# A change to a kernel

A Trainium2 kernel in raw Bass. Each change is traced through the code before it is run; then its result is given, and at the end why.

## The inputs

From the reference program:

~~~python
D_MODEL = 1024
BATCH = 1
SEQ = 256
DEPTH = 2
MLA_HEADS = 8
MLA_Q_LORA = 256
MLA_KV_LORA = 128
MLA_NOPE = 64
MLA_ROPE = 32
MLA_V = 64
MLA_WIDTH = MLA_HEADS * MLA_V
DIFF_HEADS = 4
DIFF_HEAD_DIM = 64
DIFF_WIDTH = DIFF_HEADS * 2 * DIFF_HEAD_DIM
DIFF_ROT = DIFF_HEAD_DIM // 4
ROPE_THETA = 500000.0
Q_BLOCK = 128
DEEPNORM_ALPHA = (2 * DEPTH) ** 0.25
DEEPNORM_BETA = (8 * DEPTH) ** -0.25
LN_EPS = 1e-5
RMS_EPS = 1e-6
IN_SPLITS = (MLA_Q_LORA, MLA_KV_LORA, MLA_ROPE, MLA_WIDTH,
             DIFF_WIDTH, DIFF_WIDTH, DIFF_WIDTH, DIFF_WIDTH, 2 * D_MODEL)
IN_COLS = sum(IN_SPLITS)
GRID_W = 64
CTX_LEN = 256
N_MIXERS = 2
N_HEADS = 16
N_KV_HEADS = 4
HEAD_DIM = 64
GROUP = N_HEADS // N_KV_HEADS
Q_WIDTH = N_HEADS * HEAD_DIM
KV_WIDTH = N_KV_HEADS * HEAD_DIM
WINDOW = 128
BLOCK = 128
SPAN = BLOCK + 2 * WINDOW
ROPE_BASE = 10000.0
AXIS_DIM = HEAD_DIM // 2
FOURIER_GROUPS = 4
FOURIER_GROUP_CH = D_MODEL // FOURIER_GROUPS
D_FF = 2816
N_MOD = 9
NEG_INF = -1e30
def setup_inputs(seed=0):
    out = dict(first_inputs(seed))
    for name, value in second_inputs(seed + 1).items():
        if name != "x":
            out[name + "_2"] = value
    return out
def setup_inputs(seed=0):
    import zlib
    import numpy as np
    out = dict(_drawn_inputs(seed))
    spreads = {}
    factors = {'g_q': 8.0,
     'w_q_up': 3.138,
     'g_kv': 8.0,
     'w_kv_up': 2.707,
     'diff_lambda': 3.002,
     'g_diff': 8.0,
     'w_branch_a': 2.687,
     'b_merge': 8.0,
     'mod_b_2': 4.091,
     'attn_bqkv_2': 8.0,
     'attn_sink_2': 8.0}
    for name, (base, spread) in spreads.items():
        noise = np.random.default_rng([zlib.crc32(name.encode()), seed]).standard_normal(out[name].shape)
        drawn = base * np.exp(spread * noise) if base else spread * noise
        out[name] = __import__('jax').numpy.asarray(drawn.astype(out[name].dtype))
    for name, factor in factors.items():
        out[name] = (out[name] * factor).astype(out[name].dtype)
    return out
~~~

## The kernel

This version passes the check below. Parts that the changes do not touch are left out, as marked.

~~~python
import math
from contextlib import ExitStack, contextmanager
import numpy as np
import concourse.bass as bass
from concourse import mybir
F32 = mybir.dt.float32
F32R = mybir.dt.float32r
ACT = mybir.ActivationFunctionType
ALU = mybir.AluOpType
AX = mybir.AxisListType
P = 128
TOK = 256
NT = TOK // P
D = 1024
KD = D // P
LAYERS = 2
Q_LORA, KV_LORA, ROPE = 256, 128, 32
HEADS, NOPE, DV = 8, 64, 64
QK = NOPE + ROPE
DHEADS, DD = 4, 64
DROT = DD // 4
LOW = Q_LORA + KV_LORA + ROPE
WIDE = 4608
GATE_A, Q_D, K_D, V_D, GATE_B, GATES = 0, 512, 1024, 1536, 2048, 2560
# ... lines 25 to 39 left out
MOD_COLS = N_MOD * KD
MOD_CHUNKS = N_MOD * D // 512
CTX_CHUNKS = 5 * D // 512 // LAYERS
FGROUPS, FCH = 4, 256
RAW_SLOTS = 4
PIECE = 1024
LOAD = 2 * PIECE
# ... lines 47 to 52 stand in the diff
SCORE = ["score0", "score1"]
BANKS = ACC + TURN + SCORE
DIFF_BANKS = [SCORE, ACC[2:]]
C_LAT, C_CTX, G_Q, G_KV, G_DIFF, N_SMALL = 0, KD, 2 * KD, 2 * KD + 4, 2 * KD + 6, 2 * KD + 8
class Counts:
    def __init__(self):
        self.value, self.steps = {}, {}
    def next(self, name, n=1):
        self.value[name] = self.value.get(name, 0) + n
        self.steps[name] = self.steps.get(name, 0) + n
        return self.value[name]
# ... lines 64 to 66 left out
    def loop(self, eng, times, per):
        before, steps = dict(self.value), dict(self.steps)
        with eng.Fori(0, times) as turn:
            for name, n in per.items():
                self.value[name] = before.get(name, 0) + turn * n
            yield turn
            made = {k: v - steps.get(k, 0) for k, v in self.steps.items() if v != steps.get(k, 0)}
            assert made == {k: v for k, v in per.items() if v}, f"the loop's body makes {made}, not {per}"
# ... lines 75 to 81 stand in the diff
            return scope[0].enter_context(nc.sbuf_tensor(name, shape, dt))
        def sem(name):
            return ctx.enter_context(nc.semaphore(name))
        bank = {b: ctx.enter_context(nc.psum_tensor(b, [P, 512], F32)) for b in BANKS}
        raw = sb("raw", [P, RAW_SLOTS, LOAD])
        w_hi = sb("w_hi", [P, SPLIT_SLOTS, PIECE], F32R)
        w_lo = sb("w_lo", [P, SPLIT_SLOTS, PIECE], F32R)
        x = sb("x", [P, NT, D])
        xT_hi = sb("xT_hi", [P, KD, TOK], F32R)
        xT_lo = sb("xT_lo", [P, KD, TOK], F32R)
# ... lines 92 to 101 left out
        mod_ctx = sb("mod_ctx", [P, MOD_COLS])
# ... lines 103 to 126 left out
        wide = sb("wide", [P, NT, WIDE])
        work = sb("work", [P, 3072])
        v_a = sb("v_a", [P, NT, HEADS * DV])
        qkT = sb("qkT", [P, 2 * HEADS, TOK])
# ... lines 131 to 134 left out
        low_sq = sb("low_sq", [P, 4])
# ... lines 136 to 140 left out
        diff_sq = sb("diff_sq", [P, DHEADS * NT])
# ... lines 142 to 144 left out
        k_a = work[:, 1536:3072].rearrange("p (t h n) -> p t h n", t=NT, h=HEADS)
        probs = work[:, 0:2048].rearrange("p (s n) -> p s n", s=4)
        probsT = work[:, 2048:3072].rearrange("p (s k q) -> p s k q", s=2, k=NT)
        lam_rows = work[:, 0:LAYERS * 4 * DD]
        lam_prod = work[:, 512:512 + LAYERS * 2 * DD].rearrange("p (a d) -> p a d", d=DD)
# ... lines 150 to 156 stand in the diff
        gate_row = sb("gate_row", [P, D])
        turned_more = sb("turned_more", [P, 2, 512])
        gate_diag = sb("gate_diag", [P, KD, P])
        gated = sb("gated", [P, NT, D])
# ... lines 161 to 193 left out
        moved = {b: sem(b + "_moved") for b in BANKS}
        raw_in = [sem(f"raw_in{s}") for s in range(RAW_SLOTS)]
        hi_ready = sem("hi_ready")
        lo_ready = sem("lo_ready")
        piece_done = sem("piece_done")
# ... lines 199 to 204 left out
        bias_in = sem("bias_in")
# ... lines 206 to 213 left out
        low_std = sem("low_std")
# ... lines 215 to 221 left out
        gates_ready = sem("gates_ready")
# ... lines 223 to 226 left out
        diff_std = sem("diff_std")
# ... lines 228 to 247 left out
        def _(sp):
            c = Counts()
            slot_at = [0]
            sp.dma_start(x[:], a["x"][0].rearrange("(t p) d -> p t d", p=P)).then_inc(x_in, 16)
            sp.dma_start(ident[:], a["ident"]).then_inc(x_in, 16)
            sp.dma_start(lam_rows, a["diff_lambda"].rearrange("l a d -> (l a d)").partition_broadcast(P)).then_inc(small_in, 16)
            sp.dma_start(sink[:], a["attn_sink_2"][0].partition_broadcast(P)).then_inc(small_in, 16)
# ... lines 255 to 260 left out
            ):
                sp.dma_start(small_rows[at:at + n, :], src).then_inc(small_in, 16)
            sp.dma_start(modb_rows, a["mod_b_2"].rearrange("l (v p) -> v l p", p=P)).then_inc(small_in, 16)
            def slot():
                slot_at[0] += 1
                sp.wait_ge(lo_ready, 2 * c.next("load"))
                return (slot_at[0] - 1) % RAW_SLOTS
            def load(view, src):
                s = slot()
                dst = view(raw[:, s, :])
                half = dst.shape[1] // 2
                for rows in (slice(0, half), slice(half, 2 * half)):
                    sp.dma_start(dst[:, rows, :], src[:, rows, :]).then_inc(raw_in[s], 16)
            def halves(src, n=512):
                for k in (0, 4):
                    load(lambda r: r.rearrange("p (k n) -> p k n", k=4)[:, :, 0:n], src[:, k:k + 4, :])
            w_in = a["w_in"].rearrange("l (k p) n -> l p k n", p=P)
# ... lines 278 to 281 left out
            w_out = a["w_out"].rearrange("l (k p) n -> l p k n", p=P)
            two = lambda n: lambda r: r.rearrange("p (h n) -> p h n", h=2)[:, :, 0:n]
            four = lambda r: r.rearrange("p (k n) -> p k n", k=4)
# ... lines 285 to 297 stand in the diff
                for n in range(2):
                    halves(w_out[l, :, :, n * 512:n * 512 + 512])
# ... lines 300 to 302 left out
            def ffn(l, j):
                def up(at):
                    for k in (0, 4):
                        s = slot()
                        dst = raw[:, s, :].rearrange("p (k h n) -> p k h n", k=4, h=2)
                        for h in range(2):
                            sp.dma_start(dst[:, :, h, :], w_up[l, j, :, k:k + 4, h, at]).then_inc(raw_in[s], 16)
# ... lines 310 to 333 left out
            sp.wait_ge(x_ready, 2 + 2 * LAYERS + 2 * 6)
            sp.dma_start(out[0].rearrange("(t p) d -> p t d", p=P), x[:]).then_inc(out_done, 16)
            sp.wait_ge(out_done, 16)
        @block.gpsimd
        def _(pool):
# ... lines 339 to 342 left out
            def mod_load(l, at):
                for i in range(4):
                    s = i % MOD_RING
                    pool.wait_ge(mod_step, 2 * c.next("mod load"))
                    pool.dma_start(mod_raw[:, s, :, :], w_mod[l, :, 2 * i:2 * i + 2, at]).then_inc(mod_in[s], 16)
            def mods_of(l, j):
                with c.loop(pool, 6, {"mod load": 4}) as i:
                    mod_load(l, bass.ds(i * 512 + j * (6 * 512), 512))
            def norm_rows(gamma, beta):
                pool.dma_start(ln_rows[:, 0, :], gamma.partition_broadcast(P)).then_inc(ln_in, 16)
# ... lines 353 to 364 stand in the diff
            norm_rows(a["ln_g_2"][0, 0], a["ln_b_2"][0, 0])
            mods_of(0, 2)
            mods_of(1, 0)
            pool.wait_ge(ctx_ready, 2)
            pool.dma_start(qkv_bias[:], a["attn_bqkv_2"][0].partition_broadcast(P)).then_inc(att_in, 16)
# ... lines 370 to 385 left out
        def _(pe):
            c = Counts()
            piece_at, turn_at = [0], [0]
            def piece():
                pe.wait_ge(lo_ready, c.next("piece") + RAW_PIECES)
                piece_at[0] += 1
                return (piece_at[0] - 1) % SPLIT_SLOTS
            def take(b):
                pe.wait_ge(moved[b], c.next(b))
                return bank[b]
# ... lines 396 to 403 left out
            def product(dst, xh, xl, wh, wl, start, stop):
                nc.tensor.matmul(dst, xh, wh, start=start, stop=False)
                nc.tensor.matmul(dst, xh, wl, start=False, stop=False)
                return nc.tensor.matmul(dst, xl, wh, start=False, stop=stop)
# ... lines 408 to 419 left out
            def project(banks, pieces, k0=0, n=512, after=None, xh=xT_hi, xl=xT_lo):
                dst = [take(b) for b in banks]
                for i in range(pieces):
# ... lines 423 to 432 left out
                    m.then_inc(piece_done, 1)
            def mod_sum(ctx_too):
                pe.wait_ge(mod_step, c.next("mod", 8) + 2 * MOD_RING)
                dst = take("score1")
                for i, acc in enumerate((acc_lat, acc_ctx) if ctx_too else (acc_lat,)):
                    for j in range(4):
                        m = nc.tensor.matmul(dst[:, 4 * i + j:4 * i + j + 1], acc[:, 1, j * P:j * P + P], ones[:, 0:1],
                                             start=True, stop=True)
                m.then_inc(full["score1"], 1)
# ... lines 442 to 444 left out
            dst = take(b)
            for l in range(LAYERS):
                m = nc.tensor.transpose(dst[:, l * MOD_COLS:(l + 1) * MOD_COLS], modb_rows[:, l, :],
                                        ident[0:MOD_COLS, 0:MOD_COLS])
            m.then_inc(full[b], 1)
# ... lines 450 to 467 stand in the diff
                    dst = take(b)
                    for i, f in enumerate(tiles):
# ... lines 470 to 475 left out
                for k in range(2):
                    for half in range(2):
# ... lines 478 to 481 left out
                        m.then_inc(piece_done, 1)
                dst = [take(b) for b in ACC]
                for n in range(4):
# ... lines 485 to 489 left out
                    m.then_inc(piece_done, 1)
# ... lines 491 to 525 left out
                def values(h, turned_in, v, width):
                    landed(turned_in)
                    b = ACC[h % 2]
                    dst = take(b)
                    for t in range(NT):
                        for kt in range(NT):
                            m = nc.tensor.matmul(dst[:, t * width:(t + 1) * width], probsT[:, h % 2, kt, t * P:t * P + P],
                                                 v(kt), start=kt == 0, stop=kt == NT - 1)
# ... lines 534 to 544 stand in the diff
                        head_values(h - 1)
                def diff_scores(h):
                    for m_ in range(2):
                        b = DIFF_BANKS[h % 2][m_]
                        dst = take(b)
# ... lines 550 to 557 left out
                diff_values = lambda h: values(h, turned_in[h], lambda kt: wide[:, kt, V_D + h * P:V_D + h * P + P], P)
                for h in range(DHEADS):
                    pe.wait_ge(diff_probs, c.next("probs"))
                    turned_in[h] = turn_probs(probs[:, h % 2 * 2, :])
                    if h + 2 < DHEADS:
                        diff_scores(h + 2)
# ... lines 564 to 569 stand in the diff
                             else wide[:, t, GATE_B + (k - 4) * P:GATE_B + (k - 4) * P + P])
                for n in range(2):
                    project(ACC[0:2], 2, k0=0, after=after)
# ... lines 573 to 578 left out
            def gate_rows():
                pe.wait_ge(diag_ready, c.next("diag"))
                for n in range(2):
                    b = SCORE[n]
                    nc.tensor.matmul(take(b)[:], ones[:], gate_diag[:, 4 * n:4 * n + 4, :], start=True, stop=True).then_inc(full[b], 1)
            def ffn(after, mods, then=None):
# ... lines 585 to 596 left out
                per = {"piece": 8, "acc0": 1, "acc1": 1, "acc2": 1, "acc3": 1, "turn0": 1, "turn1": 1,
# ... lines 598 to 614 left out
                for k in range(KF - 2):
# ... lines 616 to 621 left out
                    down(k, s, 1).then_inc(piece_done, 1)
                pe.wait_ge(moved[last], last_at)
                slots = [piece(), piece()]
                for n in range(2):
                    for k, s in zip((KF - 2, KF - 1), slots):
                        m = down(k, s, n)
                        if n:
                            m.then_inc(piece_done, 1)
# ... lines 630 to 729 left out
        def _(act):
            c = Counts()
            split_at, turn_at = [0], [0]
            def split(n=1):
                for _ in range(n):
                    i = split_at[0]
                    split_at[0] += 1
                    s = i // 2 % RAW_SLOTS
# ... lines 738 to 744 stand in the diff
                return bank[b]
            def products(n):
                act.wait_ge(piece_done, c.next("piece", n) + SPLIT_SLOTS)
            def step(i):
                i.then_inc(act_step, 1)
                act.wait_ge(act_step, c.next("step"))
# ... lines 751 to 760 left out
            def turn_by_feature(g, scales, place):
                src = filled(turn_bank(g))
                for i, (scale, shift) in enumerate(scales):
                    at = slice(i * TOK, i * TOK + TOK)
# ... lines 765 to 774 left out
            nc.scalar.activation(silu_c[:], cols[:, 0:2 * KD], ACT.Silu).then_inc(moved[b], 1)
# ... lines 776 to 780 left out
            def norm_root(x=x):
                for t in range(NT):
                    act.wait_ge(mean_ready, c.next("mean"))
                    step(nc.scalar.activation(squares[:, t, :], x[:, t, :], ACT.Square, bias=neg_mean[:, t:t + 1],
                                              accum_out=square_sum[:, t:t + 1]))
# ... lines 786 to 792 stand in the diff
                c.next("score1", 4)
                def chunk(banks, dst):
                    split(4)
                    products(4)
                    for t in range(NT):
                        d = dst(t)
                        nc.scalar.activation(d, bank[banks[t]][:, 0:d.shape[-1]], ACT.Copy).then_inc(moved[banks[t]], 1)
# ... lines 800 to 802 left out
                act.wait_ge(moved["acc3"], c.next("acc3 moved") + 1)
                for t in range(NT):
                    nc.scalar.activation(work[:, t * 512:t * 512 + Q_LORA], low[:, t, 0:Q_LORA], ACT.Square,
                                         accum_out=low_sq[:, t:t + 1])
                    m = nc.scalar.activation(work[:, t * 512 + Q_LORA:t * 512 + 384], low[:, t, Q_LORA:Q_LORA + KV_LORA], ACT.Square,
                                             accum_out=low_sq[:, 2 + t:3 + t])
                m.then_inc(low_sq_ready, 1)
# ... lines 810 to 817 stand in the diff
                products(4)
                for half in range(2):
                    for t in range(NT):
                        b = ACC[2 * half + t]
                        nc.scalar.activation(q_a[:, t, half * 384:half * 384 + 384], bank[b][:, 0:384], ACT.Copy).then_inc(moved[b], 1)
                split(4)
                products(4)
                for half in range(2):
                    for t in range(NT):
                        b = ACC[2 * half + t]
                        kv = bank[b][:].rearrange("p (h n) -> p h n", n=NOPE + DV)
                        nc.scalar.activation(k_a[:, t, 4 * half:4 * half + 4, 0:NOPE], kv[:, :, 0:NOPE], ACT.Copy).then_inc(kv_moved, 1)
# ... lines 830 to 837 stand in the diff
                for u in range(12):
                    b = next_turn()
                    if u % 2 == 0:
                        dst, width = (qkT[0:QK, 2 * u:2 * u + 2, :], QK) if u < 8 else (qkdT[:, 2 * (u - 8):2 * (u - 8) + 2, :], P)
# ... lines 842 to 844 left out
                def exps(b, p, h, m_, scale):
                    c.next(b)
                    for t in range(NT):
                        m = nc.scalar.activation(p[:, t * TOK:t * TOK + TOK], bank[b][:, t * TOK:t * TOK + TOK], ACT.Exp,
                                                 bias=neg_max[:, h, 2 * m_ + t:2 * m_ + t + 1], scale=scale,
                                                 accum_out=row_sum[:, h, 2 * m_ + t:2 * m_ + t + 1])
                    m.then_inc(moved[b], 1)
                for h in range(HEADS):
                    c.next(ACC[h % 2])
# ... lines 854 to 862 stand in the diff
                        exps(DIFF_BANKS[h % 2][m_], probs[:, h % 2 * 2 + m_, :], h, m_, DIFF_SCALE)
                def diff_squares(h):
                    src = filled(ACC[h % 2])
                    for t in range(NT):
                        m = nc.scalar.activation(turned[:, h % 2, t * P:t * P + P], src[:, t * P:t * P + P], ACT.Square,
                                                 accum_out=diff_sq[:, NT * h + t:NT * h + t + 1])
                    m.then_inc(diff_sq_ready, 1)
                diff_exps(0)
                diff_exps(1)
                for h in range(DHEADS):
# ... lines 873 to 878 stand in the diff
                nc.scalar.preload_act_table(ACT.Sqrt)
                inverse_root(diff_var, "diff_var", diff_inv[:], diff_std)
                turn_plain(xT_hi, range(2))
# ... lines 882 to 893 left out
            def turn_modulated(mod, j):
                act.wait_ge(moved["score1"], c.now("score1") + 1)
                scale, shift = (3 * j + 1) * KD, 3 * j * KD
# ... lines 897 to 899 left out
            def ffn(src, mods, then=None, last=False):
                nc.scalar.preload_act_table(ACT.Silu)
                def chunk(half):
                    split(4)
                    products(4)
                    for t in range(NT):
                        nc.scalar.activation(silu_g[:, half, t, :], bank[ACC[2 * half + t]][:, FC:2 * FC], ACT.Silu).then_inc(silu_done, 1)
# ... lines 907 to 911 left out
                per = {"split": 8, "raw0": 1, "raw1": 1, "raw2": 1, "raw3": 1, "piece": 8, "turn0": 1, "turn1": 1}
# ... lines 913 to 931 left out
            def attention():
# ... lines 933 to 944 left out
                def exps(h):
# ... lines 946 to 949 left out
                    nc.scalar.activation(sink_exp[:, h, :], att_neg[:, h, :], ACT.Exp, bias=sink[:, h:h + 1]).then_inc(exps_ready, 1)
# ... lines 951 to 995 left out
        def _(dve):
            c = Counts()
            split_at, turn_at = [0], [0]
            nc.vector.memset(raw[:, 0:2, :].rearrange("p s (k n) -> p s k n", k=4)[:, :, :, LOW:512], 0.0).then_inc(piece_done, SPLIT_SLOTS)
            nc.vector.memset(ones[:], 1.0).then_inc(lo_ready, RAW_PIECES)
# ... lines 1001 to 1006 left out
            nc.vector.memset(mean_factor[:], -1.0 / D)
            def split(n=1):
                for _ in range(n):
# ... lines 1010 to 1017 stand in the diff
            def filled(b):
                dve.wait_ge(full[b], c.next(b))
                return bank[b]
            def products(n):
                dve.wait_ge(piece_done, c.next("piece", n) + SPLIT_SLOTS)
# ... lines 1023 to 1027 left out
            def turn_plain(hi, lo, groups=range(4)):
                for g in groups:
                    b = turn_bank(g)
                    c.next(b)
                    dve.wait_ge(turn_hi, c.next("hi"))
                    sl = lambda r: r[:, 2 * g:2 * g + 2, :].rearrange("p k n -> p (k n)")
                    nc.vector.tensor_tensor(sl(lo), bank[b][:], sl(hi).bitcast(F32), ALU.subtract).then_inc(moved[b], 1)
            def turn_scaled_group(g, hi, lo, place):
                b = turn_bank(g)
                c.next(b)
                dve.wait_ge(turn_scaled, c.next("scaled"))
                src = place[:, 0:hi.shape[-1]]
                step(nc.vector.tensor_copy(hi, src))
                nc.vector.tensor_tensor(lo, src, hi.bitcast(F32), ALU.subtract).then_inc(moved[b], 1)
# ... lines 1042 to 1069 left out
            def layer_norm(update, scratch, x=x, ready=x_ready, rows=32, between=None):
                for t in range(NT):
                    update(t, 1)
                    nc.vector.scalar_tensor_tensor(out=neg_mean[:, t:t + 1], in0=x_sum[:, t, 0:1], scalar=x_sum[:, t, 1:2],
                                                   in1=mean_factor[:], op0=ALU.add, op1=ALU.mult).then_inc(mean_ready, 1)
                if between:
                    between()
                dve.wait_ge(ln_in, c.next("ln", rows))
                for t in range(NT):
                    dve.wait_ge(mean_ready, c.next("mean"))
                    nc.vector.scalar_tensor_tensor(out=scratch(t), in0=x[:, t, :], scalar=neg_mean[:, t:t + 1], in1=ln_rows[:, 0, :],
                                                   op0=ALU.add, op1=ALU.mult)
                    dve.wait_ge(std_ready, c.next("std"))
                    step(nc.vector.reciprocal(inv_std[:, t, 1:2], inv_std[:, t, 0:1]))
                    nc.vector.scalar_tensor_tensor(out=x[:, t, :], in0=scratch(t), scalar=inv_std[:, t, 1:2], in1=ln_rows[:, 1, :],
                                                   op0=ALU.mult, op1=ALU.add).then_inc(ready, 1)
# ... lines 1086 to 1101 left out
            def split_and_mod(n, features, ctx_too=False):
                done = 0
                for i in range(n):
                    split()
                    for k in features[done:(i + 1) * len(features) // n]:
                        mod_feature(k, ctx_too)
                    done = (i + 1) * len(features) // n
            def mod_store(l, at, ctx_too):
                src = filled("score1")
                if ctx_too:
# ... lines 1112 to 1120 stand in the diff
                                         cols[:, bass.ds(l + G_KV, 1)], diff_gain[:, bass.ds(l, 1)])):
                    nc.vector.tensor_copy(gains[:, i:i + 1], src)
                split_and_mod(8, range(8), True)
                dve.wait_ge(low_sq_ready, c.next("low_sq"))
                nc.vector.tensor_scalar(low_inv[:, 0:2], low_sq[:, 0:2], 1.0 / Q_LORA, RMS_EPS, ALU.mult, ALU.add)
                nc.vector.tensor_scalar(low_inv[:, 2:4], low_sq[:, 2:4], 1.0 / KV_LORA, RMS_EPS, ALU.mult, ALU.add).then_inc(low_var, 1)
# ... lines 1127 to 1129 left out
                dve.wait_ge(low_std, c.next("low_std"))
                step(nc.vector.reciprocal(low_inv[:], low_inv[:]))
                for t in range(NT):
                    nc.vector.tensor_scalar(low[:, t, 0:Q_LORA], low[:, t, 0:Q_LORA], low_inv[:, t:t + 1], None, ALU.mult)
                    m = nc.vector.tensor_scalar(low[:, t, Q_LORA:Q_LORA + KV_LORA], low[:, t, Q_LORA:Q_LORA + KV_LORA],
# ... lines 1135 to 1161 stand in the diff
                    if t == 0:
                        step(m)
                m.then_inc(q_ready, 1)
                dve.wait_ge(q_ready, c.next("q"))
                for t in range(NT):
                    m = nc.vector.tensor_copy(k_a[:, t, :, NOPE:QK], low[:, t, LOW - ROPE:LOW].unsqueeze(1).to_broadcast([P, HEADS, ROPE]))
                m.then_inc(k_ready, 1)
                for t in range(NT):
                    m = rotate(wide[:, t, Q_D:Q_D + 1024].rearrange("p (h n) -> p h n", n=DD)[:, :, 0:DROT], 16,
                               diff_cos[:, t, :], diff_sin[:, t, :], DROT // 2)
# ... lines 1172 to 1178 stand in the diff
                        dst, width = (qkT[0:QK, 2 * u:2 * u + 2, :], QK) if u < 8 else (qkdT[:, 2 * (u - 8):2 * (u - 8) + 2, :], P)
                        nc.vector.tensor_copy(dst.rearrange("p h n -> p (h n)"), filled(b)[0:width, :]).then_inc(moved[b], 1)
                    else:
                        c.next(b)
                scored = {}
                def maxima(h, banks, scale):
# ... lines 1185 to 1190 left out
                    nc.vector.tensor_scalar(neg_max[:, h, 0:n], row_max[:, h, 0:n], -scale, None, ALU.mult).then_inc(max_ready, 1)
# ... lines 1192 to 1194 left out
                def gate_values(h):
                    src = filled(ACC[h % 2])
                    for t in range(NT):
                        gate = wide[:, t, GATE_A + h * DV:GATE_A + h * DV + DV]
# ... lines 1199 to 1212 stand in the diff
                def gate_diff_values(h):
                    dve.wait_ge(diff_sq_ready, c.next("diff_sq"))
                    src = filled(ACC[h % 2])
                    for t in range(NT):
# ... lines 1217 to 1227 stand in the diff
                    step(nc.vector.reciprocal(row_inv[:, h, :], row_sum[:, h, :]))
                    step(nc.vector.tensor_scalar(row_inv[:, h, 2:4], row_inv[:, h, 2:4], neg_lam[:, bass.ds(l, 1)], None, ALU.mult))
                    p0, p1 = (probs[:, h % 2 * 2 + i, :].rearrange("p (t k) -> p t k", t=NT) for i in range(2))
                    for t in range(NT):
                        m = nc.vector.tensor_scalar(p0[:, t, :], p0[:, t, :], row_inv[:, h, t:t + 1], None, ALU.mult)
                    step(m)
                    for t in range(NT):
                        m = nc.vector.scalar_tensor_tensor(out=p0[:, t, :], in0=p1[:, t, :], scalar=row_inv[:, h, 2 + t:3 + t],
                                                           in1=p0[:, t, :], op0=ALU.mult, op1=ALU.add)
                    m.then_inc(diff_probs, 1)
# ... lines 1238 to 1245 stand in the diff
                nc.vector.tensor_scalar(diff_inv[:], diff_sq[:], 1.0 / (2 * DD), DIFF_EPS, ALU.mult, ALU.add).then_inc(diff_var, 1)
                dve.wait_ge(diff_std, c.next("diff_std"))
                step(nc.vector.reciprocal(diff_inv[:], diff_inv[:]))
                for h in range(DHEADS):
                    for t in range(NT):
# ... lines 1251 to 1263 stand in the diff
                        nc.vector.tensor_tensor(gate, bank[b][:], gate, ALU.mult).then_inc(moved[b], 1)
                    dve.wait_ge(moved["acc3"], c.next("acc3 moved") + 1)
                    for t in range(NT):
                        g1 = wide[:, t, GATES + n * 512:GATES + n * 512 + 512]
                        m = nc.vector.tensor_tensor(g1, g1, wide[:, t, GATES + D + n * 512:GATES + D + n * 512 + 512], ALU.add)
# ... lines 1269 to 1292 left out
            def gate_rows(mod, j, factor):
                dve.wait_ge(moved["score1"], c.now("score1") + 1)
# ... lines 1295 to 1301 left out
            def post_norm(first_half, second_half, x, ready, rows=32, between=None):
                dve.wait_ge(moved["score1"], c.now("gate"))
                def gate(t, n):
                    at, b = slice(n * 512, n * 512 + 512), ACC[2 * n + t]
                    nc.vector.tensor_tensor(gated[:, t, at], bank[b][:], gate_row[:, at], ALU.mult).then_inc(moved[b], 1)
                def add(t, n):
                    at, b = slice(n * 512, n * 512 + 512), ACC[2 * n + t]
# ... lines 1309 to 1322 left out
            def ffn(x, ready, mod, j, mods=None, rows=32, then=False):
                gate_rows(mod, j, 0.5)
                def chunk(half, features=()):
# ... lines 1326 to 1329 left out
                    for t in range(NT):
                        b = ACC[2 * half + t]
                        dve.wait_ge(silu_done, c.next("silu_done"))
                        nc.vector.tensor_tensor(hidden[:, half, t, :], bank[b][:, 0:FC], silu_g[:, half, t, :], ALU.mult).then_inc(moved[b], 1)
                def turn_hidden(k):
                    b = next_turn()
                    c.next(b)
                    dve.wait_ge(turn_hi, c.next("hi"))
                    sl = lambda r: r[:, k, :].rearrange("p k n -> p (k n)")
                    nc.vector.tensor_tensor(sl(hT_lo), bank[b][:], sl(hT_hi).bitcast(F32), ALU.subtract).then_inc(moved[b], 1)
                chunk(0)
                per = {"split": 8, "silu_done": 4, "hi": 2, "turn0": 1, "turn1": 1}
# ... lines 1342 to 1361 left out
                post_norm(lambda: dve.wait_ge(half_done, c.next("half")), lambda: products(KF), x, ready or x_ready, rows,
# ... lines 1363 to 1365 left out
            def attention():
                gate_rows(mod_lat[:, 0, :], 1, 1.0)
                dve.wait_ge(att_in, 32)
                for n in range(3):
                    split(4)
                    products(4)
                    for t in range(NT):
                        b = ACC[(0 if n % 2 == 0 else 2) + t]
                        nc.vector.tensor_tensor(qkv[:, t, n * 512:n * 512 + 512], bank[b][:], qkv_bias[:, n * 512:n * 512 + 512], ALU.add).then_inc(moved[b], 1)
# ... lines 1375 to 1401 left out
                for t in range(NT):
                    b = ACC[2 + t]
                    nc.vector.tensor_tensor(ctx_kv[:, t, :], bank[b][:], qkv_bias[:, AH * AD:], ALU.add).then_inc(moved[b], 1)
# ... lines 1405 to 1418 left out
                def maxima(h):
                    for t in range(NT):
                        b = SCORE[t]
                        nc.vector.tensor_tensor_reduce(out=att_probs[:, h % 2, t, :], in0=filled(b)[:], in1=band[:, t, :], scale=1.0,
                                                       scalar=-3.0e38, op0=ALU.add, op1=ALU.max, accum_out=att_max[:, h, t:t + 1]).then_inc(moved[b], 1)
                    dve.wait_ge(moved[SCORE[1]], c.now(SCORE[1]) + 1)
                    nc.vector.tensor_scalar(att_neg[:, h, :], att_max[:, h, :], -ATT_SCALE, neg_sink[:, h:h + 1], ALU.mult, ALU.min).then_inc(max_ready, 1)
# ... lines 1426 to 1454 left out
            def fourier():
                lat = mod_lat[:, 1, :]
                dve.wait_ge(moved["score1"], c.now("score1") + 1)
# ... lines 1458 to 1474 left out
                turn_plain(xT_hi, xT_lo)
                split(5)
                def second_half():
                    split(3)
                    products(4)
                post_norm(lambda: products(4), second_half, x, x_ready)
            for b in ACC[0:2]:
                c.next(b + " moved", LAYERS * 16)
            turn_modulated()
            ffn(x, x_ready, mod_lat[:, 0, :], 0, mods=(0, 2), then=True)
            ffn(ctx_x, ctx_ready, mod_ctx, 0, mods=(1, 0), rows=0, then=True)
            attention()
            turn_modulated()
# ... lines 1488 to 1498 left out
def shape_constants():
    at = np.arange(TOK)
# ... lines 1501 to 1531 left out
~~~

## The check

Each version is built for the chip and then run in the instruction-level simulator with its race detector on. The run must end, and the outputs must be finite and agree with the reference within bounds. A version can fail by a data race, a semaphore race, a deadlock, NaN or inf, wrong values, a read of memory that it has not written, or a refusal by the build. The simulator fills memory that was never written with NaN and refuses most reads of bytes that still belong to an earlier tile.

## Change 1, to the kernel above

~~~diff
--- before.py
+++ after.py
@@ -47,6 +47,7 @@
 RAW_PIECES = 2 * RAW_SLOTS
 SPLIT_SLOTS = 4
 LEAD = SPLIT_SLOTS - 1
+LAYER_PIECES = 64
 MOD_RING = 2
 ACC = ["acc0", "acc1", "acc2", "acc3"]
 TURN = ["turn0", "turn1"]
@@ -75,7 +76,10 @@
         for name, n in per.items():
             self.value[name] = before.get(name, 0) + times * n
             self.steps[name] = steps.get(name, 0) + times * n
-def program(nc, a, out, blocks=2):
+def piece_width(i):
+    i = i % LAYER_PIECES if i < LAYER_PIECES + LEAD else 0
+    return 384 if 24 <= i < 28 else 256 if 28 <= i < 32 else PIECE
+def program(nc, a, out):
     with ExitStack() as ctx:
         scope = [ctx]
         def sb(name, shape, dt=F32):
@@ -150,7 +154,6 @@
         modb_rows = work[0:MOD_COLS, 1024:1024 + LAYERS * P].rearrange("p (l n) -> p l n", l=LAYERS)
         small_rows = work[0:N_SMALL, 1536:1536 + P]
         rot = turned[:, 0:2, 0:HEADS * ROPE]
-        gate_bias = qkT[:, 0:HEADS, :].rearrange("p h n -> p (h n)")
         second = ExitStack()
         scope[0] = second
         ctx_x = sb("ctx_x", [P, NT, D])
@@ -285,13 +288,16 @@
             with c.loop(sp, LAYERS, {"load": 32}) as l:
                 halves(w_in[l, :, :, 0:LOW], LOW)
                 halves(w_in[l, :, :, LOW:LOW + 512])
-                with c.loop(sp, 4, {"load": 4}) as it:
-                    for u in range(2):
-                        halves(w_in[l, :, :, bass.ds(it * 1024 + (LOW + Q_D + 512 * u), 512)])
+                def wide_chunks(at):
+                    with c.loop(sp, 2, {"load": 4}) as it:
+                        for u in range(2):
+                            halves(w_in[l, :, :, bass.ds(it * 1024 + (LOW + at + 512 * u), 512)])
+                wide_chunks(Q_D)
                 for k in range(2):
                     load(two(384), w_q[l, :, k])
                 for n in range(2):
                     load(two(256), w_kv[l, :, 2 * n:2 * n + 2])
+                wide_chunks(GATES)
                 for n in range(2):
                     for w in (w_ba, w_bb):
                         load(four, w[l, :, :, n * 512:n * 512 + 512])
@@ -353,12 +359,13 @@
                 pool.dma_start(ln_rows[:, 1, :], beta.partition_broadcast(P)).then_inc(ln_in, 16)
             with c.loop(pool, LAYERS, {"x": 2, "mod load": 24}) as l:
                 pool.wait_ge(x_ready, c.next("x", 2))
-                pool.dma_start(gate_bias, a["b_merge"][l].partition_broadcast(P)).then_inc(bias_in, 16)
+                for t in range(NT):
+                    pool.dma_start(wide[:, t, GATES:GATES + 2 * D], a["b_merge"][l].partition_broadcast(P)).then_inc(bias_in, 16)
                 norm_rows(a["ln_gamma"][l], a["ln_beta"][l])
-                for n in range(3):
+                for n in range(2):
                     mod_load(0, bass.ds(l * (5 * 512) + n * 512, 512))
                 mod_load(0, bass.ds(l * 512 + CTX_CHUNKS * LAYERS * 512, 512))
-                for n in range(3, 5):
+                for n in range(2, 5):
                     mod_load(0, bass.ds(l * (5 * 512) + n * 512, 512))
             pool.wait_ge(x_ready, c.next("x", 2))
             pool.dma_start(ctx_x[:], a["ctx_2"][0].rearrange("(t p) d -> p t d", p=P)).then_inc(ctx_in, 16)
@@ -450,18 +457,17 @@
             b = next_turn()
             m = nc.tensor.transpose(take(b)[:, 0:N_SMALL], small_rows, ident[0:N_SMALL, 0:N_SMALL])
             m.then_inc(full[b], 1)
-            per = {"piece": 64, "x": 2, "turn0": 16, "turn1": 16, "acc0": 16, "acc1": 16, "acc2": 12, "acc3": 12,
+            per = {"piece": 64, "x": 2, "turn0": 16, "turn1": 16, "acc0": 14, "acc1": 14, "acc2": 14, "acc3": 14,
                    "score0": 9, "score1": 15, "mod": 48, "low": 1, "q": 1, "k": 1, "rot": 1, "probs": DHEADS, "y": 1, "merged": 1}
             with c.loop(pe, LAYERS, per):
                 pe.wait_ge(x_ready, c.next("x", 2))
                 after = turn(lambda t, k: x[:, t, k * P:k * P + P])
                 project(ACC[0:2], 4, n=LOW, after=after)
                 project(ACC[2:4], 4)
-                for n in range(8):
+                for n in range(4):
                     project(ACC[n % 2 * 2:n % 2 * 2 + 2], 4)
-                    if n % 4 == 0:
+                    if n % 2 == 0:
                         mod_sum(True)
-                mod_sum(True)
                 pe.wait_ge(low_ready, c.next("low"))
                 for tiles in (range(2), range(2, 3)):
                     b = next_turn()
@@ -534,11 +540,25 @@
                     m.then_inc(full[b], 1)
                 scores(0)
                 turned_in = {}
+                def gate_pieces(h):
+                    if h % 2 == 0:
+                        for b in ACC[2:4]:
+                            take(b)
+                    for i in range(2):
+                        s = piece()
+                        for t in range(NT):
+                            for kk in range(2):
+                                k = 4 * (h % 2) + 2 * i + kk
+                                m = product(bank[ACC[2 + t]][:], xT_hi[:, k, t * P:t * P + P], xT_lo[:, k, t * P:t * P + P],
+                                            w_hi[:, s, kk * 512:kk * 512 + 512], w_lo[:, s, kk * 512:kk * 512 + 512],
+                                            k == 0, k == KD - 1)
+                        m.then_inc(piece_done, 1)
                 head_values = lambda h: values(h, turned_in[h], lambda kt: v_a[:, kt, h * DV:h * DV + DV], DV)
                 for h in range(HEADS):
                     ready = c.now(SCORE[h % 2]) + 1
                     if h + 1 < HEADS:
                         scores(h + 1)
+                    gate_pieces(h)
                     pe.wait_ge(moved[SCORE[h % 2]], ready)
                     turned_in[h] = turn_probs(probs[:, h % 4, :])
                     if h:
@@ -564,6 +584,7 @@
                     if h:
                         diff_values(h - 1)
                 diff_values(DHEADS - 1)
+                mod_sum(True)
                 landed(*ACC[0:2])
                 pe.wait_ge(y_ready, c.next("y"))
                 after = turn(lambda t, k: wide[:, t, GATE_A + k * P:GATE_A + k * P + P] if k < 4
@@ -738,7 +759,8 @@
                     if i % 2 == 0:
                         act.wait_ge(raw_in[s], 32 * c.next(f"raw{s}"))
                     act.wait_ge(piece_done, c.next("split"))
-                    nc.scalar.activation(w_hi[:, i % SPLIT_SLOTS, :], raw[:, s, i % 2 * PIECE:i % 2 * PIECE + PIECE],
+                    n = piece_width(i)
+                    nc.scalar.activation(w_hi[:, i % SPLIT_SLOTS, 0:n], raw[:, s, i % 2 * PIECE:i % 2 * PIECE + n],
                                          ACT.Copy).then_inc(hi_ready, 1)
             def filled(b):
                 act.wait_ge(full[b], c.next(b))
@@ -786,7 +808,7 @@
                     nc.scalar.activation(inv_std[:, t, 0:1], square_sum[:, t:t + 1], ACT.Sqrt, bias=eps[:], scale=1.0 / D).then_inc(std_ready, 1)
             split(LEAD)
             per = {"split": 64, "raw0": 8, "raw1": 8, "raw2": 8, "raw3": 8, "piece": 64, "step": NT,
-                   "turn0": 16, "turn1": 16, "score0": 9, "score1": 15, "acc0": 6, "acc1": 6, "acc2": 2, "acc3": 2, "acc3 moved": 12,
+                   "turn0": 16, "turn1": 16, "score0": 9, "score1": 15, "acc0": 6, "acc1": 6, "acc2": 2, "acc3": 2, "acc3 moved": 14,
                    "low_var": 1, "max": HEADS + DHEADS, "diff_var": 1, "mean": NT}
             with c.loop(act, LAYERS, per):
                 turn_plain(xT_hi)
@@ -810,8 +832,6 @@
                 inverse_root(low_var, "low_var", low_inv[:], low_std)
                 for n in range(4):
                     chunk(ACC[n % 2 * 2:n % 2 * 2 + 2], lambda t: wide[:, t, Q_D + 512 * n:Q_D + 512 * n + 512])
-                split(16)
-                c.next("piece", 16)
                 turn_by_feature(0, [(gains[:, k:k + 1], None) for k in range(2)], places[0])
                 turn_by_feature(1, [(gains[:, 2:3], None)], places[1])
                 split(4)
@@ -830,8 +850,8 @@
                         nc.scalar.activation(v_a[:, t, half * 256:half * 256 + 256].rearrange("p (h n) -> p h n", n=DV),
                                              kv[:, :, NOPE:NOPE + DV], ACT.Copy).then_inc(moved[b], 1)
                 nc.scalar.preload_act_table(ACT.Silu)
-                act.wait_ge(moved["acc3"], c.next("acc3 moved", 6) + 1)
-                c.next("acc3 moved", 5)
+                act.wait_ge(moved["acc3"], c.next("acc3 moved", 4) + 1)
+                c.next("acc3 moved", 9)
                 nc.scalar.activation(wide[:, :, GATE_A:GATE_A + 512], wide[:, :, GATE_A:GATE_A + 512], ACT.Silu)
                 nc.scalar.activation(wide[:, :, GATE_B:GATE_B + 512], wide[:, :, GATE_B:GATE_B + 512], ACT.Silu).then_inc(silu_ready, 1)
                 nc.scalar.preload_act_table(ACT.Exp)
@@ -854,9 +874,8 @@
                     c.next(next_turn())
                     act.wait_ge(max_ready, c.next("max"))
                     exps(SCORE[h % 2], probs[:, h % 4, :], h, 0, MLA_SCALE)
-                    gate = wide[:, :, GATES + h * 256:GATES + h * 256 + 256]
-                    m = nc.scalar.activation(gate, gate, ACT.Tanh, scale=0.5)
-                m.then_inc(gates_ready, 1)
+                    split(2)
+                c.next("piece", 16)
                 def diff_exps(h):
                     act.wait_ge(max_ready, c.next("max"))
                     for m_ in range(2):
@@ -873,6 +892,10 @@
                     c.next(next_turn())
                     if h + 2 < DHEADS:
                         diff_exps(h + 2)
+                    gate = wide[:, :, GATES + h * 512:GATES + h * 512 + 512]
+                    m = nc.scalar.activation(gate, gate, ACT.Tanh, scale=0.5)
+                    if h == DHEADS - 1:
+                        m.then_inc(gates_ready, 1)
                     if h:
                         diff_squares(h - 1)
                 diff_squares(DHEADS - 1)
@@ -1010,8 +1033,9 @@
                     i = split_at[0]
                     split_at[0] += 1
                     dve.wait_ge(hi_ready, c.next("split"))
-                    nc.vector.tensor_tensor(w_lo[:, i % SPLIT_SLOTS, :], raw[:, i // 2 % RAW_SLOTS, i % 2 * PIECE:i % 2 * PIECE + PIECE],
-                                            w_hi[:, i % SPLIT_SLOTS, :].bitcast(F32), ALU.subtract).then_inc(lo_ready, 1)
+                    n = piece_width(i)
+                    nc.vector.tensor_tensor(w_lo[:, i % SPLIT_SLOTS, 0:n], raw[:, i // 2 % RAW_SLOTS, i % 2 * PIECE:i % 2 * PIECE + n],
+                                            w_hi[:, i % SPLIT_SLOTS, 0:n].bitcast(F32), ALU.subtract).then_inc(lo_ready, 1)
             def step(i):
                 i.then_inc(dve_step, 1)
                 dve.wait_ge(dve_step, c.next("step"))
@@ -1112,9 +1136,9 @@
                     nc.vector.tensor_tensor(mod_ctx[:, at], src[:, 4:8], modb[:, l, at], ALU.add)
                 nc.vector.tensor_tensor(mod_lat[:, l, at], src[:, 0:4], modb[:, l, at], ALU.add).then_inc(moved["score1"], 1)
             split(LEAD)
-            per = {"split": 64, "piece": 64, "step": 50, "mod": 48, "mod_ctx": 40, "mod_in0": 12, "mod_in1": 12, "turn0": 16, "turn1": 16, "score0": 9, "score1": 15, "acc0": 6, "acc1": 6, "acc2": 2, "acc3": 2,
-                   "hi": 10, "low_sq": 1, "low_std": 1, "acc3 moved": 12, "bias": 16, "silu": 1, "gates": 1,
-                   "diff_sq": DHEADS, "diff_std": 1, "mean": NT, "std": NT, "scaled": 4, "acc2 moved": 12, "ln": 32, "q": 1}
+            per = {"split": 64, "piece": 64, "step": 52, "mod": 48, "mod_ctx": 40, "mod_in0": 12, "mod_in1": 12, "turn0": 16, "turn1": 16, "score0": 9, "score1": 15, "acc0": 6, "acc1": 6, "acc2": 2, "acc3": 2,
+                   "hi": 10, "low_sq": 1, "low_std": 1, "acc3 moved": 14, "bias": 32, "silu": 1, "gates": 1,
+                   "diff_sq": DHEADS, "diff_std": 1, "mean": NT, "std": NT, "scaled": 4, "acc2 moved": 14, "ln": 32, "q": 1}
             with c.loop(dve, LAYERS, per) as l:
                 turn_plain(xT_hi, xT_lo)
                 for i, src in enumerate((cols[:, bass.ds(2 * l + G_Q, 1)], cols[:, bass.ds(2 * l + G_Q + 1, 1)],
@@ -1135,27 +1159,18 @@
                                                 low_inv[:, 2 + t:3 + t], None, ALU.mult)
                 m.then_inc(low_ready, 1)
                 ctx_chunk = lambda n: (0, bass.ds(l * (4 * CTX_CHUNKS) + 4 * n, 4), True)
-                for n in range(4):
-                    split_and_mod(4, range(2 * n, 2 * n + 2), True)
-                    if n == 1:
-                        mod_store(*ctx_chunk(0))
-                c.next("piece", 24)
-                dve.wait_ge(bias_in, c.next("bias", 16))
-                for n in range(4):
-                    split_and_mod(4, range(2 * n, 2 * n + 2), True)
-                    products(4)
-                    for t in range(NT):
-                        b = ACC[n % 2 * 2 + t]
-                        nc.vector.tensor_tensor(wide[:, t, GATES + n * 512:GATES + n * 512 + 512], bank[b][:],
-                                                gate_bias[:, n * 512:n * 512 + 512], ALU.add).then_inc(moved[b], 1)
-                    if n == 1:
-                        mod_store(*ctx_chunk(1))
+                split_and_mod(4, range(0, 4), True)
+                split_and_mod(3, range(4, 7), True)
+                mod_store(*ctx_chunk(0))
+                split_and_mod(1, (7,), True)
+                split_and_mod(4, range(0, 4))
+                split_and_mod(3, range(4, 7))
+                mod_store(*ctx_chunk(1))
+                split_and_mod(1, (7,))
                 turn_scaled_group(0, cT_hi[:, 0:2, :].rearrange("p k n -> p (k n)"), cT_lo[:, 0:2, :].rearrange("p k n -> p (k n)"), places[0])
                 turn_scaled_group(1, cT_hi[:, 2, :], cT_lo[:, 2, :], places[1])
-                split_and_mod(4, range(0, 4))
-                mod_store(*ctx_chunk(2))
-                split_and_mod(4, range(4, 8))
-                dve.wait_ge(moved["acc3"], c.next("acc3 moved", 6) + 1)
+                split(8)
+                dve.wait_ge(moved["acc3"], c.next("acc3 moved", 4) + 1)
                 for t in range(NT):
                     m = rotate(q_a[:, t, :].rearrange("p (h n) -> p h n", n=QK)[:, :, NOPE:QK], HEADS,
                                mla_cos[:, t, :], mla_sin[:, t, :], ROPE // 2)
@@ -1172,7 +1187,6 @@
                     if t == 0:
                         step(m)
                 m.then_inc(diff_rotated, 1)
-                mod_store(0, bass.ds(l * 4 + 4 * CTX_CHUNKS * LAYERS, 4), False)
                 for u in range(12):
                     b = next_turn()
                     if u % 2:
@@ -1199,14 +1213,23 @@
                         m = nc.vector.scalar_tensor_tensor(out=gate, in0=src[:, t * DV:t * DV + DV], scalar=row_inv[:, h, t:t + 1],
                                                            in1=gate, op0=ALU.mult, op1=ALU.mult)
                     m.then_inc(moved[ACC[h % 2]], 1)
+                mod_store(0, bass.ds(l * 4 + 4 * CTX_CHUNKS * LAYERS, 4), False)
                 maxima(0, SCORE[0:1], MLA_SCALE)
                 dve.wait_ge(silu_ready, c.next("silu"))
+                dve.wait_ge(bias_in, c.next("bias", 16 * NT))
+                c.next("piece", 32)
                 for h in range(HEADS):
                     if h + 1 < HEADS:
                         maxima(h + 1, [SCORE[(h + 1) % 2]], MLA_SCALE)
+                    split_and_mod(2, (h,), True)
                     dve.wait_ge(moved[SCORE[h % 2]], scored[SCORE[h % 2], h])
                     step(nc.vector.reciprocal(row_inv[:, h, 0:NT], row_sum[:, h, 0:NT]))
                     move_probs(h)
+                    if h % 2:
+                        products(4)
+                        for t in range(NT):
+                            gate = wide[:, t, GATES + h // 2 * 512:GATES + h // 2 * 512 + 512]
+                            nc.vector.tensor_tensor(gate, bank[ACC[2 + t]][:], gate, ALU.add).then_inc(moved[ACC[2 + t]], 1)
                     if h:
                         gate_values(h - 1)
                 gate_values(HEADS - 1)
@@ -1217,11 +1240,10 @@
                         gate = wide[:, t, GATE_B + h * P:GATE_B + h * P + P]
                         m = nc.vector.tensor_tensor(gate, src[:, t * P:t * P + P], gate, ALU.mult)
                     m.then_inc(moved[ACC[h % 2]], 1)
-                c.next("acc2 moved", 7)
-                c.next("acc3 moved", 1)
+                c.next("acc2 moved", 9)
+                c.next("acc3 moved", 5)
                 maxima(0, DIFF_BANKS[0], DIFF_SCALE)
                 maxima(1, DIFF_BANKS[1], DIFF_SCALE)
-                dve.wait_ge(gates_ready, c.next("gates"))
                 for h in range(DHEADS):
                     for b in DIFF_BANKS[h % 2]:
                         dve.wait_ge(moved[b], scored[b, h])
@@ -1238,8 +1260,6 @@
                     move_probs(h)
                     if h + 2 < DHEADS:
                         maxima(h + 2, DIFF_BANKS[h % 2], DIFF_SCALE)
-                    gate = wide[:, :, GATES + h * 512:GATES + h * 512 + 512]
-                    nc.vector.tensor_scalar(gate, gate, 0.5, 0.5, ALU.mult, ALU.add)
                     if h:
                         gate_diff_values(h - 1)
                 gate_diff_values(DHEADS - 1)
@@ -1251,13 +1271,18 @@
                         y = wide[:, t, GATE_B + h * P:GATE_B + h * P + P]
                         m = nc.vector.tensor_scalar(y, y, diff_inv[:, NT * h + t:NT * h + t + 1], None, ALU.mult)
                 m.then_inc(y_ready, 1)
+                mod_store(*ctx_chunk(2))
                 turn_plain(xT_hi, xT_lo, range(2))
                 for g in range(2):
                     sl = lambda r: r[:, 4 + 2 * g:6 + 2 * g, :].rearrange("p k n -> p (k n)")
                     turn_scaled_group(2 + g, sl(xT_hi), sl(xT_lo), places[g])
-                c.next("piece", 8)
+                dve.wait_ge(gates_ready, c.next("gates"))
                 for n in range(2):
                     split_and_mod(4, range(4 * n, 4 * n + 4), True)
+                    for half in range(2):
+                        gate = wide[:, :, GATES + half * D + n * 512:GATES + half * D + n * 512 + 512]
+                        m = nc.vector.tensor_scalar(gate, gate, 0.5, 0.5, ALU.mult, ALU.add)
+                    step(m)
                     products(4)
                     for i, b in enumerate(ACC):
                         gate = wide[:, i % 2, GATES + i // 2 * D + n * 512:GATES + i // 2 * D + n * 512 + 512]
~~~

### Trace

**1. Hunks in order.**
- Constant `LAYER_PIECES = 64`, function `piece_width(i)`; `program` loses its unused-looking `blocks` argument.
- `gate_bias` (alias of `qkT`) removed.
- SP: `wide_chunks(Q_D)`, then w_q and w_kv, then `wide_chunks(GATES)`; touches `raw`.
- Pool: bias goes by two DMAs into `wide[:, t, GATES:...]`; mod chunk order becomes 0, 1, lat, 2, 3, 4.
- PE: four wide projections, new `gate_pieces` on acc2/acc3 in the head loop, one `mod_sum(True)` after the last diff values.
- ACT: narrow splits, `split(2)` per head, Tanh moved to the diff loop, "acc3 moved" counts.
- DVE: narrow splits, moved mod stores, gate add in the head loop, 0.5/0.5 scaling moved to the merge, counts.

**2. Piece order and widths.** SP loads: low 2, GATE_A 2, wide 8, w_q 2, w_kv 2, gates 8, branch 4, w_out 4 = 32, matching `{"load": 32}`. As 0-based pieces: 0-3, 4-7, 8-23, w_q 24-27, w_kv 28-31, gates 32-47, branches 48-55, w_out 56-63. `piece_width` gives 384 for 24-27 and 256 for 28-31, the widths of `two(384)` and `two(256)`, each piece starting at `i % 2 * PIECE`. LEAD splits are i = 0, 1, 2; the body traces i = 3..66; 64, 65, 66 map to 0, 1, 2, full width. Both layers run the same traced body and later i give 0, full. Slots: four loads precede the Fori and its body holds four, so w_q gets slots 0, 1 and w_kv 2, 3, agreeing with `i // 2 % RAW_SLOTS`. The last gate column is 416 + 2560 + 1024 + 512 + 512 = 5024 = LOW + WIDE. The exact q and kv matmul operands are left out; their destinations are 384 wide for q, and kv has four pieces of 256.

**3. Split and piece totals.** ACT: 3, then 24 splits in six chunks, reaching 27; +4 = 31, +4 = 35, eight heads × 2 = 51, leaving 16 to 67. Before: 24 + 16 + 8 = 48; now 24 + 8 + 16 = 48. Pieces: 24 + 4 + 4 + `c.next("piece", 16)` = 48, as before. DVE: 8 + 8 + 8 + 8 + 16 = 48 splits; pieces 32 + 4×4 = 48, before 24 + 16 + 8 = 48. These agree.

**4. Bank counts.** PE acc2: 1 (GATE_A) + 2 + q 1 + kv 1 + gates 4 + diff scores 2 + merge 2 + out 1 = 14. acc0: 1 + 2 + 1 + 1 + heads 4 + diff values 2 + merge 2 + out 1 = 14. ACT waits for acc3 evacuation 1, then `c.next(..., 4)` = 5, which is 1 + 2 + q + kv; +9 = 14. DVE waits for 4 (q evacuated), +5 = 9 before the diff maxima, which is 5 + 4 gate adds. acc2 +9 is the same. What remained before was 12 − 7 = 5 for acc2; now 14 − 9 = 5. Consistent.

**5. Can the head loop deadlock?** With 1-based pieces, `gate_pieces(h)` consumes 33+2h and 34+2h. At h = 0, DVE has split through 35, so `lo_ready` suffices. ACT's `split(2)` writes 36 and 37 and needs 33 pieces done (`piece_done` ≥ 37 with 4 initial). Piece 33 is in `gate_pieces(0)`, which follows only `scores(1)`. DVE's `split_and_mod(2)` waits for `hi_ready` from that ACT split. Middle, h = 3: ACT writes 42, 43 and needs 39; PE runs 39, 40 after `scores(4)`, which takes score0 freed by `exps(2)`. DVE `maxima(4)` needs `scores(4)`, already ahead of `gate_pieces(3)`. Last, h = 7: pieces 47, 48 done, splits 50, 51 need 47. Even h takes acc2/acc3: at h = 2, evacuation 6 comes from DVE's h = 1 add, whose `products(4)` needs pieces 33-36, with 36 in `gate_pieces(1)`. DVE `move_probs(1)` before it needs `turn_probs(1)`, which PE issues after `gate_pieces(1)` without needing that add. No cycle.

**6. Is the gate sum intact?** `k = 4 * (h % 2) + 2 * i + kk` runs 0..7 over two heads. `start` is `k == 0` in each of two banks; values use acc0/acc1 in between. The Trainium skill's PSUM page says a `first_mm` clears bits only in its own bank, so other groups do not disturb the open one. The increment sits on the last matmul (t = 1, kk = 1), and TensorE matmuls complete in program order. Chunk h // 2 lands at GATES + 512·(h // 2), matching the load order. Does something overwrite `xT_hi`/`xT_lo` before head 7? The printed writers after the diff loop are ACT's `turn_plain(xT_hi, range(2))` and DVE's `turn_plain(xT_hi, xT_lo, range(2))` and `turn_scaled_group`, whose PE turn stands behind all gate matmuls. Allocations of `cT_hi` and `places` are left out, so an alias with xT cannot be judged.

**7. Bias bytes.** DMA writes `wide` GATES after `x_ready`; DVE waits `bias_in` for 16·NT = 32 before the first add. Both DMAs share the semaphore, but only their full total is waited for, as the DMA page requires. Layer 1: could the DMA overwrite gates still read? `x_ready` follows the output products, which follow the merged turn and the merge. Old readers are finished.

**8. Mod chunks.** DVE features: chunk 0 in the first eight splits, chunk 1, lat with ctx false, chunk 2 over heads (one feature each), chunk 3 in the merge. Pool order matches. PE sums: after pieces 12 and 20, then the lat sum (left out; the total of 6×8 = 48 requires it), then chunk 2 after `diff_values`. At piece 20, feature 7 of chunk 1 stands after split 19, which needs only 15 pieces. Store 0 follows split 18, needing 14 pieces, reachable after the first sum. Store 1 follows split 26, needing 22, reachable after the second. Each store precedes feature 7 of the next chunk; PE reads `acc[:, 1, :]`. The body of `mod_feature` is left out, but this holds if slot 1 is written by the final feature. The older order ran feature 1 before the previous store, which fits slot 1 being written late.

**9. score1 numbering.** PE now has three sums before the scores and one between the diff scores and the y turn. ACT skips four at the layer start; does it wait too high in the heads? Its `exps` only calls `c.next(b)` and waits on `max_ready`. Its next full wait is the y turn, behind all four sums, so the number is right. DVE counts in real order: stores 0, 1, lat, maxima, store 2, turns. The lat store precedes `maxima(0)`, so `scores(1)` can take score1. PE's new sum takes score1 after `diff_exps(2)`; DVE's store does not wait on the turn that follows it.

**10. Tanh and scaling.** Is Tanh ordered after the gate adds? `diff_exps(0)` waits for a `max_ready` DVE issues after head 7's add, and the DVE queue is strict FIFO; several instructions stand between. Tanh shares the exp table set per the ScalarE page. DVE waits `gates_ready`, on Tanh h = 3, scales 2 halves × 2 n = all 2048 columns, and `step(m)` precedes the multiply. Two added steps make 50 → 52. The in-place operands keep SBUF placement.

**11. Weighing.** No new allocation, and every printed count closes. The riskiest access is `gate_pieces` writing acc2/acc3 during attention, closed by `take(b)` and DVE's `products(4)` with its `moved` increments. Remaining doubt lies in the left-out aliases of `cT_hi`/`places` and in `mod_feature`. The forecast is a pass.

Verdict before the run: it passes the check (chance of passing: 84 in 100).

### Result

The version deadlocked.

~~~text
DeadlockException: Deadlock detected!
simulate(): machine quiescent with 46 timeline(s) still parked — deadlock:
  core 0 I-10616: parked on SemWait { wait: SyncWait { sync_type: semaphore, id: 108, ant_name: Some("acc0_moved"), wait_mode: sem_ge_imm, wait_value: Some(40), wait_reg: None }, receive_overhead_ns: 7 }
  core 0 I-12297: parked on SemWait { wait: SyncWait { sync_type: semaphore, id: 121, ant_name: Some("lo_ready"), wait_mode: sem_ge_reg, wait_value: None, wait_reg: Some("SP_tmp_674") }, receive_overhead_ns: 0 }
  core 0 I-12447: parked on SemWait { wait: SyncWait { sync_type: semaphore, id: 133, ant_name: Some("mod_step"), wait_mode: sem_ge_reg, wait_value: None, wait_reg: Some("Pool_tmp_1697") }, receive_overhead_ns: 8 }
[cut]
~~~

## Trying a fix

The printed part of the message names an immediate wait for `acc0_moved` to reach 40; SP's `lo_ready` and Pool's `mod_step` waits belong to other timelines, and the rest is cut. An immediate fits a wait traced outside a `Fori`. The change cuts PE's acc0 and acc1 takes per layer from 16 to 14, but DVE, after the layers, still runs `c.next(b + " moved", LAYERS * 16)`. Its base is 32 where 28 takes occur. The first `ffn` likely adds seven evacuations, six chunks and one down product, and `take` implies one initial count. So the semaphore stops at 28 + 7 + 1 = 36, while 32 + 7 + 1 = 40 is awaited. The repair must make DVE's base match the takes; acc2 and acc3 carry 14 through `per` already.

~~~diff
--- before.py
+++ after.py
@@ -1505,5 +1505,5 @@
                 post_norm(lambda: products(4), second_half, x, x_ready)
             for b in ACC[0:2]:
-                c.next(b + " moved", LAYERS * 16)
+                c.next(b + " moved", LAYERS * 14)
             turn_modulated()
             ffn(x, x_ready, mod_lat[:, 0, :], 0, mods=(0, 2), then=True)
~~~

With base 28 the first wait after the feed-forward asks for 36, which its own evacuations reach, and acc1 is mended by the same line. Every later acc0 and acc1 wait falls by four, to the count the layers really give. No space or instruction is added. The risk is a second stale count in a left-out line, or a value fault in the layers that the deadlock hid; the printed totals of the other banks close, so a pass is likely. Chance of passing: 88 in 100.

The patched version passed the check.

The run confirms the cause: with 28 as DVE's base the program ends and its values agree, though the patched version was not run on a chip. The seven evacuations in the first `ffn` rest partly on left-out lines and were not shown singly. The patch cures the fault. It corrects waits that asked for too much, adds no order and gives up nothing of the change. The printed code shows no other place to mend.

## Why change 1 failed

The rule comes from the code: a count skipped after a loop must equal the increments that the loop really makes. Before the change PE's `per` gave acc0 and acc1 16 takes per layer, which the constant in DVE's skip matched. Two of the four gate chunks per layer then used acc0 and acc1; now all four use acc2 and acc3.

SP and Pool likely park only as a result, because DVE no longer splits pieces or adds mod features. A chip would hang too, since such a wait compares a semaphore with a value that never arrives; the Trainium skill's page on hangs lists unsatisfiable semaphore waits as a cause.

The trace in hindsight. Step 4 did half the work. It counted acc0 at 14 per layer, down from the 16 that the diff removes from PE's `per`, but it looked for dependants of that number only inside the layer loop. The place that no step visited is the unchanged printed line `c.next(b + " moved", LAYERS * 16)` after it. The key `"acc0 moved"` is absent from DVE's `per`, so this constant alone carries it across the layers.

Step 11's "every printed count closes" is therefore false. Step 5's "No cycle" holds only for the head loop it traced; the hang lies later. The piece and split totals of step 3, the acc2 and acc3 counts of step 4 and the score1 order of step 9 hold, and the patched version keeps all of that code unchanged.

To carry over. When a change alters how often a loop uses a bank or semaphore, search the whole program, unchanged code after the loop included, for constants that skip that loop's increments, and recompute each one against the new per-trip count.
